# Earlier scan-input loads and split output-gather waits in the first (pool and S5) layer, with setup scratch moved and weight preparation reordered

A Trainium2 kernel in raw Bass, reviewed for correctness before it was run.

## The reference

~~~python
import math
import jax, jax.numpy as jnp
from jax import lax
import numpy as np
D_MODEL = 1024
BATCH = 1
SEQ = 512
DEPTH = 2
CHUNK = 64
QBLOCK = 128
EPS = 1e-6
ADA_STD = 0.2
D_FF = 4 * D_MODEL
MIX_A = D_MODEL // 2
POOL_WINDOWS = (2, 4, 8, 16)
POOL_GROUPS = len(POOL_WINDOWS)
POOL_CH = MIX_A // POOL_GROUPS
MIX_B = D_MODEL - MIX_A
SSM_GROUP = 16
SSM_GROUPS = MIX_B // SSM_GROUP
SSM_STATE = 64
DT_MIN = 1e-3
DT_MAX = 1e-1
HEAD_DIM = 64
C_HEADS = (D_MODEL // 2) // HEAD_DIM
D_HEADS = (D_MODEL // 2) // HEAD_DIM
C_W = C_HEADS * HEAD_DIM
D_W = D_HEADS * HEAD_DIM
IDX_HEADS = 8
IDX_DIM = 64
IDX_SCALE = (IDX_HEADS ** -0.5) * (IDX_DIM ** -0.5)
TOPK_MAX = 256
IN_CD_WIDTHS = (C_W, C_W, C_W, IDX_HEADS * IDX_DIM, IDX_DIM, IDX_HEADS, D_W, D_W, D_W)
IN_CD = sum(IN_CD_WIDTHS)
N_EVEN = (DEPTH + 1) // 2
N_ODD = DEPTH // 2
kernel_name = "hybrid_pool_s5_dsa_stickbreak_trunk"
def _rmsnorm(x, g):
    xf = x.astype(jnp.float32)
    y = xf * lax.rsqrt(jnp.mean(xf * xf, axis=-1, keepdims=True) + EPS)
    return (y * g.astype(jnp.float32)).astype(x.dtype)
def _modulate(x, c, g, w, b):
    m = (c @ w + b)[:, None, :]
    shift, scale, gate = jnp.split(m, 3, axis=-1)
    h = _rmsnorm(x, g) * (1.0 + scale) + shift
    return h, 1.0 + gate
def _to_blocks(a):
    b, l = a.shape[:2]
    return jnp.moveaxis(a.reshape(b, l // QBLOCK, QBLOCK, *a.shape[2:]), 1, 0)
def _from_blocks(a):
    a = jnp.moveaxis(a, 0, 1)
    return a.reshape(a.shape[0], a.shape[1] * a.shape[2], -1)
def _pool_mixer(u, w_pool, scale):
    bsz, L, _ = u.shape
    ug = u.astype(jnp.float32).reshape(bsz, L, POOL_GROUPS, POOL_CH)
    cs = jnp.concatenate([jnp.zeros((bsz, 1, POOL_GROUPS, POOL_CH), jnp.float32),
                          jnp.cumsum(ug, axis=1)], axis=1)
    t = jnp.arange(L)
    pooled = []
    for g, win in enumerate(POOL_WINDOWS):
        lo = jnp.maximum(t + 1 - win, 0)
        cnt = jnp.minimum(t + 1, win).astype(jnp.float32)
        pooled.append((cs[:, 1:, g] - cs[:, lo, g]) / cnt[None, :, None])
    p = jnp.stack(pooled, axis=2) - ug
    y = jnp.einsum('blgc,gcd->blgd', p, w_pool.astype(jnp.float32))
    return (y.reshape(bsz, L, MIX_A) * scale.astype(jnp.float32)).astype(u.dtype)
def _ssm_combine(e1, e2):
    a1r, a1i, b1r, b1i = e1
    a2r, a2i, b2r, b2i = e2
    return (a2r * a1r - a2i * a1i,
            a2r * a1i + a2i * a1r,
            a2r * b1r - a2i * b1i + b2r,
            a2r * b1i + a2i * b1r + b2i)
def _s5_mixer(u, lam_re, lam_im, log_dt, b_re, b_im, c_re, c_im, d_skip, w_glu, b_glu):
    bsz, L, _ = u.shape
    f32 = jnp.float32
    ug = u.astype(f32).reshape(bsz, L, SSM_GROUPS, SSM_GROUP)
    lr, li = lam_re.astype(f32), lam_im.astype(f32)
    dt = jnp.exp(log_dt.astype(f32))[:, None]
    mag = jnp.exp(lr * dt)
    ar, ai = mag * jnp.cos(li * dt), mag * jnp.sin(li * dt)
    den = lr * lr + li * li
    zr = ((ar - 1.0) * lr + ai * li) / den
    zi = (ai * lr - (ar - 1.0) * li) / den
    br, bi = b_re.astype(f32), b_im.astype(f32)
    bbr = zr[..., None] * br - zi[..., None] * bi
    bbi = zr[..., None] * bi + zi[..., None] * br
    xr = jnp.einsum('blgc,gpc->blgp', ug, bbr)
    xi = jnp.einsum('blgc,gpc->blgp', ug, bbi)
    a_r = jnp.broadcast_to(ar, (1, L, SSM_GROUPS, SSM_STATE))
    a_i = jnp.broadcast_to(ai, (1, L, SSM_GROUPS, SSM_STATE))
    _, _, hr, hi = lax.associative_scan(_ssm_combine, (a_r, a_i, xr, xi), axis=1)
    y = (jnp.einsum('gcp,blgp->blgc', c_re.astype(f32), hr)
         - jnp.einsum('gcp,blgp->blgc', c_im.astype(f32), hi)
         + d_skip.astype(f32).reshape(SSM_GROUPS, SSM_GROUP) * ug)
    y = jax.nn.gelu(y.reshape(bsz, L, MIX_B))
    y = y * jax.nn.sigmoid(y @ w_glu.astype(f32) + b_glu.astype(f32))
    return y.astype(u.dtype)
def _alibi_slopes(n_heads):
    return jnp.exp2(-8.0 * jnp.arange(1, n_heads + 1, dtype=jnp.float32) / n_heads)
def _dsa_mixer(q, k, v, qi, ki, wi):
    L = q.shape[1]
    topk = min(TOPK_MAX, L // 4)
    key_chunk = jnp.arange(L) // CHUNK
    slopes = _alibi_slopes(C_HEADS)
    nb = L // QBLOCK
    def step(args):
        qb, qib, wib, t0 = args
        t = t0 + jnp.arange(QBLOCK)
        q_chunk = t // CHUNK
        adm = key_chunk[None, :] <= q_chunk[:, None]
        rel = jax.nn.relu(jnp.einsum('bqhd,bsd->bqhs', qib, ki))
        score = jnp.einsum('bqhs,bqh->bqs', rel, wib) * IDX_SCALE
        score = jnp.where(adm[None], score, -jnp.inf)
        _, sel = lax.top_k(score, topk)
        valid = (sel // CHUNK) <= q_chunk[None, :, None]
        kg = jax.vmap(lambda kb, ib: kb[ib])(k, sel)
        vg = jax.vmap(lambda vb, ib: vb[ib])(v, sel)
        logits = jnp.einsum('bqhd,bqkhd->bhqk', qb, kg) * (HEAD_DIM ** -0.5)
        dist = jnp.abs(t[None, :, None] - sel).astype(jnp.float32)
        logits = logits - slopes[None, :, None, None] * dist[:, None]
        logits = jnp.where(valid[:, None], logits, -jnp.inf)
        p = jax.nn.softmax(logits, axis=-1)
        return jnp.einsum('bhqk,bqkhd->bqhd', p, vg)
    out = lax.map(step, (_to_blocks(q), _to_blocks(qi), _to_blocks(wi),
                         jnp.arange(nb, dtype=jnp.int32) * QBLOCK))
    return _from_blocks(out)
def _stick_breaking_mixer(q, k, v):
    L = q.shape[1]
    pos = jnp.arange(L)
    nb = L // QBLOCK
    def step(args):
        qb, t0 = args
        t = t0 + jnp.arange(QBLOCK)
        z = jnp.einsum('bqhd,bshd->bhqs', qb, k) * (HEAD_DIM ** -0.5)
        causal = (pos[None, :] < t[:, None])[None, None]
        log_keep = jnp.where(causal, jax.nn.log_sigmoid(-z), 0.0)
        after = lax.cumsum(log_keep, axis=3, reverse=True) - log_keep
        w = jnp.where(causal, jnp.exp(jax.nn.log_sigmoid(z) + after), 0.0)
        return jnp.einsum('bhqs,bshd->bqhd', w, v)
    out = lax.map(step, (_to_blocks(q), jnp.arange(nb, dtype=jnp.int32) * QBLOCK))
    return _from_blocks(out)
def _ab_mixer(h, w_in, w_out, pool_w, pool_scale, lam_re, lam_im, log_dt,
              b_re, b_im, c_re, c_im, d_skip, w_glu, b_glu):
    proj = h @ w_in
    ua, ub = proj[..., :MIX_A], proj[..., MIX_A:]
    ya = _pool_mixer(ua, pool_w, pool_scale)
    yb = _s5_mixer(ub, lam_re, lam_im, log_dt, b_re, b_im, c_re, c_im, d_skip, w_glu, b_glu)
    return jnp.concatenate([ya, yb], axis=-1) @ w_out
def _cd_mixer(h, w_in, w_out):
    bsz, L, _ = h.shape
    f32 = jnp.float32
    proj = (h @ w_in).astype(f32)
    offs = np.cumsum(IN_CD_WIDTHS)[:-1].tolist()
    qc, kc, vc, qi, ki, wi, qd, kd, vd = jnp.split(proj, offs, axis=-1)
    hd = lambda a, n: a.reshape(bsz, L, n, -1)
    oc = _dsa_mixer(hd(qc, C_HEADS), hd(kc, C_HEADS), hd(vc, C_HEADS),
                    hd(qi, IDX_HEADS), ki, wi)
    od = _stick_breaking_mixer(hd(qd, D_HEADS), hd(kd, D_HEADS), hd(vd, D_HEADS))
    y = jnp.concatenate([oc, od], axis=-1).astype(h.dtype)
    return y @ w_out
def _sq_relu_mlp(h, w1, w2):
    a = jax.nn.relu(h @ w1)
    return (a * a) @ w2
def setup_inputs(seed: int = 0) -> dict:
    key = jax.random.key(seed)
    ks = jax.random.split(key, 26)
    f32 = jnp.float32
    nrm = lambda k, shape, s: jax.random.normal(k, shape, f32) * s
    D = D_MODEL
    G, P, C = SSM_GROUPS, SSM_STATE, SSM_GROUP
    return {
        "x": nrm(ks[0], (BATCH, SEQ, D), 1.0),
        "c": nrm(ks[1], (BATCH, D), 1.0),
        "norm_g": 1.0 + nrm(ks[2], (DEPTH, 2, D), 0.1),
        "ada_w": nrm(ks[3], (DEPTH, 2, D, 3 * D), ADA_STD * D ** -0.5),
        "ada_b": nrm(ks[4], (DEPTH, 2, 3 * D), 0.01),
        "mlp_w1": nrm(ks[5], (DEPTH, D, D_FF), D ** -0.5),
        "mlp_w2": nrm(ks[6], (DEPTH, D_FF, D), D_FF ** -0.5),
        "ab_w_in": nrm(ks[7], (N_EVEN, D, MIX_A + MIX_B), D ** -0.5),
        "ab_w_out": nrm(ks[8], (N_EVEN, MIX_A + MIX_B, D), (MIX_A + MIX_B) ** -0.5),
        "pool_w": nrm(ks[9], (N_EVEN, POOL_GROUPS, POOL_CH, POOL_CH), POOL_CH ** -0.5),
        "pool_scale": 1.0 + nrm(ks[10], (N_EVEN, MIX_A), 0.1),
        "ssm_lam_re": -0.5 + nrm(ks[11], (N_EVEN, G, P), 0.01),
        "ssm_lam_im": jnp.pi * jnp.arange(P, dtype=f32) + nrm(ks[12], (N_EVEN, G, P), 0.01),
        "ssm_log_dt": jax.random.uniform(ks[13], (N_EVEN, G), f32, math.log(DT_MIN), math.log(DT_MAX)),
        "ssm_b_re": nrm(ks[14], (N_EVEN, G, P, C), (2 * C) ** -0.5),
        "ssm_b_im": nrm(ks[15], (N_EVEN, G, P, C), (2 * C) ** -0.5),
        "ssm_c_re": nrm(ks[16], (N_EVEN, G, C, P), (2 * P) ** -0.5),
        "ssm_c_im": nrm(ks[17], (N_EVEN, G, C, P), (2 * P) ** -0.5),
        "ssm_d": nrm(ks[18], (N_EVEN, MIX_B), 1.0),
        "glu_w": nrm(ks[19], (N_EVEN, MIX_B, MIX_B), MIX_B ** -0.5),
        "glu_b": nrm(ks[20], (N_EVEN, MIX_B), 0.01),
        "cd_w_in": nrm(ks[21], (N_ODD, D, IN_CD), D ** -0.5),
        "cd_w_out": nrm(ks[22], (N_ODD, C_W + D_W, D), (C_W + D_W) ** -0.5),
        "final_g": 1.0 + nrm(ks[23], (D,), 0.1),
    }
def reference(x, c, norm_g, ada_w, ada_b, mlp_w1, mlp_w2, ab_w_in, ab_w_out, pool_w, pool_scale,
              ssm_lam_re, ssm_lam_im, ssm_log_dt, ssm_b_re, ssm_b_im, ssm_c_re, ssm_c_im, ssm_d,
              glu_w, glu_b, cd_w_in, cd_w_out, final_g):
    for i in range(DEPTH):
        j = i // 2
        h, gate = _modulate(x, c, norm_g[i, 0], ada_w[i, 0], ada_b[i, 0])
        if i % 2 == 0:
            y = _ab_mixer(h, ab_w_in[j], ab_w_out[j], pool_w[j], pool_scale[j],
                          ssm_lam_re[j], ssm_lam_im[j], ssm_log_dt[j], ssm_b_re[j], ssm_b_im[j],
                          ssm_c_re[j], ssm_c_im[j], ssm_d[j], glu_w[j], glu_b[j])
        else:
            y = _cd_mixer(h, cd_w_in[j], cd_w_out[j])
        x = x + gate * y
        h, gate = _modulate(x, c, norm_g[i, 1], ada_w[i, 1], ada_b[i, 1])
        x = x + gate * _sq_relu_mlp(h, mlp_w1[i], mlp_w2[i])
    return _rmsnorm(x, final_g)
_drawn_inputs = setup_inputs
def setup_inputs(seed=0):
    import zlib
    import numpy as np
    out = dict(_drawn_inputs(seed))
    spreads = {}
    factors = {'ssm_lam_re': 64.0,
     'ssm_b_re': 3.076,
     'ssm_b_im': 3.373,
     'ssm_c_re': 3.248,
     'ssm_c_im': 3.056,
     'glu_b': 25.979}
    for name, (base, spread) in spreads.items():
        noise = np.random.default_rng([zlib.crc32(name.encode()), seed]).standard_normal(out[name].shape)
        drawn = base * np.exp(spread * noise) if base else spread * noise
        out[name] = __import__('jax').numpy.asarray(drawn.astype(out[name].dtype))
    for name, factor in factors.items():
        out[name] = (out[name] * factor).astype(out[name].dtype)
    return out
~~~

## The kernel before

This version passed the check below.

Parts that the change does not touch are left out, as marked.

~~~python
import math
import concourse.bass as bass
from concourse import mybir
ALU = mybir.AluOpType
ACT = mybir.ActivationFunctionType
F32 = mybir.dt.float32
F32R = mybir.dt.float32r
I32 = mybir.dt.int32
AX_X = mybir.AxisListType.X
P = 128
D = 1024
L = 512
KC = D // P
NB = L // P
FF = 4 * D
SQ = KC - 1
SLOT = 256
QUARTERS = 4
QT = FF // QUARTERS // P
EPS = 1e-6
CHUNK = 64
HALF = D // 2
G, S, C = 32, 64, 16
RUN = P // C
NRUN = L // RUN
GT = G // 2
WINDOWS = (2, 4, 8, 16)
PAD = 16
H, HD = 8, 64
TOPK = 128
IDX_SCALE = (8 ** -0.5) * (64 ** -0.5)
SLOPES = [2.0 ** (-8.0 * (h + 1) / H) for h in range(H)]
UNSEEN = -1.0e30
TAKEN = -3.0e38
FAR = 1.0e30
ADA_Q = 3 * D // 4
ADA_RING = 3
ADA_FIRST = 10
def trunk(nc, x, c, norm_g, ada_w, ada_b, mlp_w1, mlp_w2, ab_w_in, ab_w_out, pool_w, pool_scale,
          ssm_lam_re, ssm_lam_im, ssm_log_dt, ssm_b_re, ssm_b_im, ssm_c_re, ssm_c_im, ssm_d,
          glu_w, glu_b, cd_w_in, cd_w_out, final_g, out):
    cursor = [(nc.sbuf_base + 63) // 64 * 64]
    def place(name, shape, dt=F32, offset=None):
        size = 4 * math.prod(shape[1:])
        if offset is None:
            offset = cursor[0]
            cursor[0] += (size + 31) // 32 * 32
        return nc.alloc_sbuf_tensor_at(name, shape, dt, offset=offset)
    xT = place("xT", [P, KC, L])
    h_at = cursor[0]
    h_hi = place("h_hi", [P, KC, L], F32R)
    h_lo = place("h_lo", [P, KC, L], F32R)
    raw = [place(f"w_raw{i}", [P, 8, SLOT]) for i in range(2)]
    w_at = cursor[0]
    w_hi = [place(f"w_hi{i}", [P, 8, SLOT], F32R) for i in range(2)]
    w_lo = [place(f"w_lo{i}", [P, 8, SLOT], F32R) for i in range(2)]
    ada_ring_at = cursor[0]
    ada_ring = place("ada_ring", [P, ADA_RING, ADA_Q])
    ada_acc = place("ada_acc", [P, ADA_Q])
    ident = place("ident", [P, P])
    ones = place("ones", [P, P])
    pa = place("pa", [P, P])
    pb = place("pb", [P, 72])
    mods = place("mods", [P, 4, 24])
    eps_t = place("eps_t", [P, 8])
    recip = place("recip", [P, PAD])
    small = place("small", [P, 64])
    wi_t = place("wi_t", [P, NB, 8])
    work = [place(f"work{i}", [P, L + PAD]) for i in range(2)]
    work_b_at = cursor[0]
    work += [place(f"work{i}", [P, L + PAD]) for i in (2, 3)]
    ada_acc_b = place("ada_acc_b", [P, ADA_Q], F32, offset=work_b_at)
    sumsq = place("sumsq", [P, L])
    rstd = place("rstd", [P, L])
    pool_w_t = place("pool_w_t", [P, 4, P])
    arena = cursor[0]
    def lay(at, name, shape, dt=F32):
        t = place(name, shape, dt, offset=at[0])
        at[0] += (4 * math.prod(shape[1:]) + 31) // 32 * 32
        return t
    ada_first = place("ada_first", [P, ADA_FIRST, ADA_Q], F32, offset=w_at)
    at = [h_at]
    x_nat = lay(at, "x_nat", [P, NB, D])
    g_tmp = lay(at, "g_tmp", [P, GT, RUN + 1, C])
    raw_a = lay(at, "raw_a", [P, P])
    raw_c = lay(at, "raw_c", [KC, P])
    raw_b = lay(at, "raw_b", [48, P])
    raw_dt2 = lay(at, "raw_dt2", [GT, 2])
    raw_dt = lay(at, "raw_dt", [GT, P])
    c_nat = [lay(at, f"c_nat{i}", [P, 4, 2, S]) for i in range(2)]
    assert at[0] <= h_at + 2 * 4 * KC * L
    at = [arena]
    f_at = arena
    f_re = lay(at, "f_re", [P, GT, RUN, C])
    f_im = lay(at, "f_im", [P, GT, RUN, C])
    at[0] += 512
    g_re = lay(at, "g_re", [P, GT, RUN + 1, C])
    g_ni = lay(at, "g_ni", [P, GT, RUN + 1, C])
    toep = lay(at, "toep", [P, G, P])
    e_at = at[0]
    e_re = lay(at, "e_re", [P, GT, P])
    e_im = lay(at, "e_im", [P, GT, P])
    u_at = at[0]
    u_run = lay(at, "u_run", [P, G, NRUN])
    rot_c = lay(at, "rot_c", [P, GT, NRUN])
    rot_s = lay(at, "rot_s", [P, GT, NRUN])
    assert at[0] <= nc.sbuf_usable_end, (at[0], nc.sbuf_usable_end)
    at = [f_at]
    ub = lay(at, "ub", [P, 4, RUN, NRUN])
    kr = place("kr", [2 * C, GT, P], F32, offset=at[0])
    ua = lay(at, "ua", [P, 4, L + PAD])
    at = [f_at]
    b_re = lay(at, "b_re", [P, GT, 2, NRUN])
    b_im = place("b_im", [P, GT, 2, NRUN], F32, offset=h_at + 4 * KC * L + 2 * KC * L)
    y_act = place("y_act", [P, 4, L], F32, offset=f_at)
    at = [e_at]
    s_re = lay(at, "s_re", [P, GT, NRUN])
    s_im = lay(at, "s_im", [P, GT, NRUN])
    s_t1 = lay(at, "s_t1", [P, GT, NRUN])
    s_t2 = lay(at, "s_t2", [P, GT, NRUN])
    sq_x = place("sq_x", [P, 4, L], F32, offset=e_at + 8192)
    f_tmp = place("f_tmp", [P, GT, RUN, C], F32, offset=e_at)
    y_run = place("y_run", [P, G, NRUN], F32, offset=e_at)
    at = [e_at]
    yg_hi = lay(at, "yg_hi", [P, 4, L], F32R)
    yg_lo = lay(at, "yg_lo", [P, 4, L], F32R)
    y_t = place("y_t", [P, 4, L], F32, offset=u_at)
    gate_t = place("gate_t", [P, 4, L], F32, offset=u_at)
    cat_f = place("cat_f", [P, 4, L], F32, offset=u_at + 8192)
    at = [u_at]
    sm = lay(at, "sm", [P, 32, GT])
    pw_re = lay(at, "pw_re", [P, GT, RUN + 1])
    pw_im = lay(at, "pw_im", [P, GT, RUN + 1])
    pw_ni = lay(at, "pw_ni", [P, GT, RUN + 1])
    cb = [lay(at, f"cb{i}", [P, GT, C]) for i in range(2)]
    bb = [lay(at, f"bb{i}", [P, GT, C]) for i in range(2)]
    assert at[0] <= u_at + 8192
    at = [u_at + 8192]
    bz = [lay(at, f"bz{i}", [P, GT, C]) for i in range(2)]
    bd = [lay(at, f"bd{i}", [P, GT, 2 * C]) for i in range(2)]
    skip = lay(at, "skip", [2 * C, GT])
    fold = lay(at, "fold", [2 * C, C])
    skip_d = lay(at, "skip_d", [2 * C, GT, C])
    assert at[0] <= u_at + 16384
    at = [arena]
    a_hi = lay(at, "a_hi", [P, QT, L], F32R)
    a_lo = lay(at, "a_lo", [P, QT, L], F32R)
    ada_l1_ring = lay(at, "ada_l1_ring", [P, 16, ADA_Q])
    assert at[0] <= nc.sbuf_usable_end, (at[0], nc.sbuf_usable_end)
    at = [arena]
    qk = {}
    for name in ("qd", "kd", "vd", "qc", "kc", "vc"):
        qk[name] = lay(at, name, [P, 4, L])
    sel_at = [0, P, P + 2 * P, P + 2 * P + 3 * P]
    dsel = lay(at, "dsel", [P, sum((i + 1) * P for i in range(NB))])
    tri = lay(at, "tri", [P, P])
    idx_at = at[0]
    qi_t = lay(at, "qi_t", [P, 4, L])
    ki_t = lay(at, "ki_t", [P, L])
    dist = lay(at, "dist", [P, L])
    sc_at = [0, 0, 2 * P, 5 * P]
    score = lay(at, "score", [P, 9 * P])
    at = [idx_at]
    W1 = sum((NB - j) * P for j in range(NB))
    z_at = [0, 4 * P, 7 * P, 9 * P]
    z_sb = [lay(at, f"z_sb{i}", [P, W1]) for i in range(2)]
    sp_sb = [lay(at, f"sp_sb{i}", [P, W1]) for i in range(2)]
    pT = lay(at, "pT", [P, NB, L])
    assert at[0] <= nc.sbuf_usable_end, (at[0], nc.sbuf_usable_end)
    p_at = [0, P, 3 * P, 6 * P]
    wi_row = place("wi_row", [8, L], F32, offset=ada_ring_at)
    probs_b = place("probs_b", [P, 10 * P], F32, offset=ada_ring_at)
    def probs(step, i):
        if step % 2:
            return probs_b[:, p_at[i]:p_at[i] + (i + 1) * P]
        return work[i][:, 0:(i + 1) * P]
    y_out = place("y_out", [P, NB, D], F32, offset=arena)
    psum = nc.alloc_psum_tensor("psum", [P, 8 * L], F32)
    bank = [psum[:, i * L:(i + 1) * L] for i in range(8)]
    u_dram = nc.dram_tensor("u_scratch", (HALF, L), F32, kind="Internal").ap()
    y_dram = nc.dram_tensor("y_scratch", (HALF, L), F32, kind="Internal").ap()
    def sem(name):
        return nc.alloc_semaphore(name)
    def cols(w, c0, n=SLOT):
        return w.rearrange("(k p) n -> p k n", p=P)[:, :, c0:c0 + n]
    slots = []
    AB_IN = len(slots)
    slots += [cols(ab_w_in[0], c0) for c0 in (HALF, HALF + SLOT, 0, SLOT)]
    GLU = len(slots)
    slots += [glu_w[0].rearrange("(k p) n -> p k n", p=P)]
    AB_OUT = len(slots)
    slots += [cols(ab_w_out[0], c0) for c0 in range(0, D, SLOT)]
    MLP = [len(slots)]
    slots += [None] * (8 * QUARTERS)
    CD_IN = len(slots)
    CD = dict(qc=0, kc=512, vc=1024, qi=1536, ki=2048, wi=2112, qd=2120, kd=2632, vd=3144)
    cd_order = ["qi", "ki", "qd", "kd", "vd", "qc", "kc", "vc"]
    cd_slots = []
    for name in cd_order:
        for half in range(1 if name == "ki" else 2):
            cd_slots.append((name, half))
            slots.append(None if name == "ki" else cols(cd_w_in[0], CD[name] + half * SLOT))
    KI = CD_IN + cd_slots.index(("ki", 0))
    CD_OUT = len(slots)
    slots += [cols(cd_w_out[0], c0) for c0 in range(0, D, SLOT)]
    MLP.append(len(slots))
    slots += [None] * (8 * QUARTERS)
    NSLOT = len(slots)
    INDEX = [(i, h) for i in range(1, NB) for h in range(8)]
    INDEX_GROUP = 4
# ... lines 211 to 228 left out
    for n in range(NSLOT):
        first_tile.append(len(drains))
        for _ in range(tiles_of[n]):
            by_dve = AB_OUT <= n < AB_OUT + 4 or CD_OUT <= n < CD_OUT + 4 or \
                any(m <= n < m + 32 and (n - m) % 8 >= 4 for m in MLP)
            drained[by_dve] += 1
# ... lines 235 to 272 left out
    dve_n = [0]
    pool_own = sem("pool_own")
    pool_n = [0]
    setup_act = sem("setup_act")
    setup_dve = sem("setup_dve")
    powers = sem("powers")
    c_ready = sem("c_ready")
    bd_ready = sem("bd_ready")
    g_ready = sem("g_ready")
    f_ready = sem("f_ready")
    mats_ps = sem("mats_ps")
    mats_out = sem("mats_out")
    kr_ready = sem("kr_ready")
    toep_zero = sem("toep_zero")
    toep_in = sem("toep_in")
    rot_ready = sem("rot_ready")
    ub_ready = sem("ub_ready")
    u_out = sem("u_out")
    ada_l1 = [sem(f"ada_l1_in{i}") for i in range(8)]
    c_in = sem("c_in")
    c_ps = sem("c_ps")
    cn_in = sem("cn_in")
    x_squared = sem("x_squared")
    sq_ready = sem("sq_ready")
    u_in = sem("u_in")
    ua_pad = sem("ua_pad")
    ua_ready = sem("ua_ready")
    pooled = sem("pooled")
    pool_ps = sem("pool_ps")
    pool_free = sem("pool_free")
    inj_ps = sem("inj_ps")
    inj_read = sem("inj_read")
    states = sem("states")
    y_ps = sem("y_ps")
    y_copied = sem("y_copied")
    y_out_s = sem("y_out_s")
    y_in = sem("y_in")
    gelu_hi = sem("gelu_hi")
    gelu_lo = sem("gelu_lo")
    gate_act = sem("gate_act")
    cat_mid = sem("cat_mid")
    cat_hi = sem("cat_hi")
    cat_ready = sem("cat_ready")
    l1_consts = sem("l1_consts")
    wi_ps = sem("wi_ps")
    wi_ready = sem("wi_ready")
    idx_ps = sem("idx_ps")
    idx_rel = sem("idx_rel")
    idx_acc = sem("idx_acc")
    dsel_ready = sem("dsel_ready")
    proj = sem("proj_copied")
    z_ps = sem("z_ps")
    z_copied = sem("z_copied")
    z_abs = sem("z_abs")
    z_soft = sem("z_soft")
    sp_diag = sem("sp_diag")
    sp_ready = sem("sp_ready")
    r_ps = sem("r_ps")
    r_used = sem("r_used")
    w_exp = sem("w_exp")
    w_ready = sem("w_ready")
    o_ps = sem("o_ps")
    o_free = sem("o_free")
    s_ps = sem("s_ps")
    s_used = sem("s_used")
    max_ready = sem("max_ready")
    p_exp = sem("p_exp")
    p_ready = sem("p_ready")
    t_ps = sem("t_ps")
    t_copied = sem("t_copied")
    oc_ps = sem("oc_ps")
    fin_t = sem("fin_t")
    fin_ps = sem("fin_ps")
# ... lines 346 to 353 left out
    ADA_STEPS = 8 * 4
    ADA_EARLY = 8 * 3
    ADA_PE = 8
# ... lines 357 to 361 left out
    def _(sp):
# ... lines 363 to 368 left out
        sp.dma_start(raw_b[12:16, :], rows(glu_b[0])).then_inc(small_in, 16)
        def load(n, src, q=None):
            if n >= 2:
                sp.wait_ge(lo_ready, n - 1 + (0 if q is None else 8 * q))
            dst = raw[n % 2][:, :, :]
            if n == GLU:
                dst = dst.rearrange("p a b -> p (a b)").rearrange("p (k n) -> p k n", k=4)
            sp.dma_start(dst, src).then_inc(raw_in[n % 2], 16)
        def load_ada(e):
            u = e // 8
            if e < ADA_EARLY:
                r, buf, signal = ADA_FIRST, ada_first, ada_in0
            else:
                r, buf, signal = ADA_RING, ada_ring, ada_in
            at_ = e if e < ADA_EARLY else e - ADA_EARLY
            if at_ >= r:
                if e - r < ADA_PE:
                    sp.wait_ge(ada_used_pe, e - r + 1)
                else:
                    sp.wait_ge(ada_used, e - r + 1 - ADA_PE)
            sp.dma_start(buf[:, at_ % r, :], ada_src(u // 4, u % 4, e % 8)).then_inc(signal[at_ % r], 16)
        ada_next = [0]
        def more_ada(count):
            for _ in range(count):
                load_ada(ada_next[0])
                ada_next[0] += 1
        more_ada(2)
        sp.dma_start(x_nat[:, :, :], x[0].rearrange("(t p) d -> p t d", p=P)).then_inc(x_in, 16)
        more_ada(12)
        load(0, slots[0])
        more_ada(ADA_EARLY - 14)
        load(1, slots[1])
        load(2, slots[2])
        sp.wait_ge(kr_ready, 1)
        sp.wait_ge(toep_zero, 1)
        for m in range(RUN):
            for g2 in range(2):
                sp.dma_start(
                    toep[m * C:(m + 1) * C, :, :].rearrange("c (t g) n -> c g t n", g=2)[
                        :, g2, :, (RUN - 1 - m) * C:],
                    kr[g2 * C:(g2 + 1) * C, :, 0:(m + 1) * C]).then_inc(toep_in, 16)
        more_ada(ADA_RING)
        load(3, slots[3])
        more_ada(8 - ADA_RING)
        load(GLU, slots[GLU])
        load(AB_OUT, slots[AB_OUT])
        more_ada(16)
        more_ada(8)
        load(AB_OUT + 1, slots[AB_OUT + 1])
        more_ada(4)
        load(AB_OUT + 2, slots[AB_OUT + 2])
        more_ada(4)
        load(AB_OUT + 3, slots[AB_OUT + 3])
        assert ada_next[0] == 2 * ADA_STEPS
        sp.wait_ge(cat_ready, 8)
        def quarter(layer, q):
            n0 = MLP[layer]
            for i in range(8):
                load(n0 + i, w1_src(layer, q, i) if i < 4 else w2_src(layer, q, i - 4), q)
                if layer == 0:
                    for e in (2 * i, 2 * i + 1):
                        sp.wait_ge(ada_used, 2 * ADA_STEPS - ADA_PE - 16 + e + 1 + 16 * q)
                        sp.dma_start(ada_l1_ring[:, e, :], ada_src(2 + e // 8, q, e % 8))\
                          .then_inc(ada_l1[i], 16)
        with sp.Fori(0, QUARTERS) as q:
            quarter(0, q)
        for n in range(CD_IN, MLP[1]):
            if n == KI:
                sp.wait_ge(lo_ready, n - 1)
                for c0, src, w in ((0, CD["ki"], HD), (HD, CD["ki"], HD), (2 * HD, CD["wi"], 8)):
                    sp.dma_start(raw[n % 2][:, :, c0:c0 + w], cols(cd_w_in[0], src, w))\
                      .then_inc(raw_in[n % 2], 16)
            else:
                load(n, slots[n])
        with sp.Fori(0, QUARTERS) as q:
            quarter(1, q)
        for k in range(KC):
            sp.wait_ge(fin_copied, k + 1)
            sp.dma_start(out[0].rearrange("(t p) d -> p t d", p=P)[:, :, k * P:(k + 1) * P],
# ... lines 448 to 450 left out
    def _(pool):
# ... lines 452 to 507 left out
        pool.wait_ge(ua_pad, 1)
        for ct in range(4):
            pool.wait_ge(act_drain, drains[first_tile[AB_IN + 2] + ct][1])
            if ct:
                pool.wait_ge(pooled, ct)
            u = ua[:, ct, :]
            src, step = u, 1
            for r in range(ct + 1):
                settle()
                dst = work[r % 2][:, :]
                own(pool.tensor_tensor(dst[:, PAD:], src[:, PAD:], src[:, PAD - step:PAD + L - step],
                                       ALU.add))
                src, step = dst, 2 * step
            win = WINDOWS[ct]
            settle()
            own(pool.tensor_tensor(src[:, PAD:PAD + win], src[:, PAD:PAD + win], recip[:, 0:win],
# ... lines 524 to 527 left out
        for k in range(SQ):
            d = drains[first_tile[AB_OUT] + k]
            square_tile(k, lambda: pool.wait_ge(dve_drain, d[1]))
        normalise()
# ... lines 532 to 585 left out
    def _(act):
# ... lines 587 to 605 left out
        act.dma_start(pool_w_t[:, :, :], pool_w[0].rearrange("g c d -> c g d")).then_inc(poolw_in, 16)
        def prep(n, q=None):
            m, over = n, 0
            if q is not None:
# ... lines 610 to 615 left out
        act.wait_ge(params, 1)
        act.activation(sm[:, 0, :], pb[:, 56:72], ACT.Exp).then_inc(setup_act, 1)
        act.wait_ge(setup_dve, 1)
        act.activation(sm[:, 4, :], sm[:, 1, :], ACT.Exp).then_inc(setup_act, 1)
        act.activation(sm[:, 5, :], sm[:, 1, :], ACT.Exp, scale=float(RUN)).then_inc(setup_act, 1)
        act.activation(sm[:, 6, :], sm[:, 3, :], ACT.Sin).then_inc(setup_act, 1)
        act.activation(sm[:, 7, :], sm[:, 3, :], ACT.Sin, scale=0.5).then_inc(setup_act, 1)
        for k in range(KC):
            act.wait_ge(xT_ps, k + 1)
# ... lines 625 to 627 left out
            act.activation(sq_x[:, k % 4, :], bank[k % 4], ACT.Square).then_inc(x_squared, 1)
        norms = [0]
        def norm_rstd(last_tile=None):
            norms[0] += 1
            if last_tile is not None:
                act.wait_ge(dve_drain, drains[last_tile][1])
                act.activation(work[2][:, 0:L], xT[:, KC - 1, :], ACT.Square).then_inc(last_square, 1)
            act.wait_ge(norm_sum, norms[0])
            own(act.activation(rstd[:, :], bank[6], ACT.Ln, scale=1.0 / D, bias=eps_t[:, 0:1]))
            settle()
            act.activation(rstd[:, :], rstd[:, :], ACT.Exp, scale=-0.5).then_inc(rstd_ready, 1)
        def modulate(a):
            act.wait_ge(mods_ready, a + 1)
            for k in range(KC):
                act.wait_ge(xn_ready, 8 * a + k + 1)
                act.activation(h_hi[:, k, :], work[k % 2][:, 0:L], ACT.Identity,
                               scale=mods[:, a, 8 + k:9 + k], bias=mods[:, a, k:k + 1]).then_inc(hh_ready, 1)
        norm_rstd()
        for i in range(8):
            act.wait_ge(mats_ps, i + 1)
            dst = (e_re, e_im)[i // 4][:, (i % 4) * 4:(i % 4) * 4 + 4, :]
            act.activation(dst.rearrange("p t n -> p (t n)"), bank[4 + i % 2], ACT.Copy).then_inc(mats_out, 1)
        for i in range(8, 12):
            act.wait_ge(mats_ps, i + 1)
            t = (i - 8) * 4
            act.activation(kr[:, t:t + 4, :].rearrange("p t n -> p (t n)"), bank[4 + i % 2][0:2 * C, :],
                           ACT.Copy).then_inc(mats_out, 1)
        act.wait_ge(ada_used_pe, ADA_PE)
        act.wait_ge(ada_used, ADA_EARLY - ADA_PE)
        prep(0)
        modulate(0)
        def copy_tile(t, dst, src=None, **kw):
            act.wait_ge(tile_done, t + 1)
            act.activation(dst, bank[t % 4] if src is None else src, ACT.Copy, **kw).then_inc(act_drain, 1)
        def u_by_runs():
            act.wait_ge(u_out, 16 * 4)
            act.wait_ge(rot_ready, 1)
            for m in range(RUN):
                j = RUN - 1 - m
                act.dma_start(u_run[m * C:(m + 1) * C, :, :],
                              u_dram.rearrange("(g c) t -> c g t", c=C)[:, :, j * NRUN:(j + 1) * NRUN])\
                   .then_inc(u_in, 16)
        for n in range(AB_IN, GLU):
            prep(n + 1)
            if n == AB_IN + 2:
                u_by_runs()
            for r in range(2):
                t = first_tile[n] + r
                if n < AB_IN + 2:
                    ct = 2 * (n - AB_IN) + r
                    copy_tile(t, ub[:, ct, :, :], bank[t % 4].rearrange("p (k j) -> p j k", j=RUN))
                    act.wait_ge(act_drain, drains[t][1])
                    act.dma_start(u_dram[ct * P:(ct + 1) * P, :],
                                  ub[:, ct, :, :].rearrange("p j k -> p (j k)")).then_inc(u_out, 16)
                else:
                    act.wait_ge(toep_in, 16 * 2 * RUN)
                    copy_tile(t, ua[:, 2 * (n - AB_IN - 2) + r, PAD:])
        prep(AB_OUT)
        for half in range(2):
            for b in (2 * half, 2 * half + 1):
                act.wait_ge(y_ps, b + 1)
                act.activation(y_run[:, b * 8:b * 8 + 8, :].rearrange("p g k -> p (g k)"), bank[b],
                               ACT.Copy).then_inc(y_copied, 1)
            act.wait_ge(y_copied, 2 * half + 2)
            g0 = half * G // 2
            for i in range(RUN):
                act.dma_start(
                    y_dram.rearrange("(g c) t -> c g t", c=C)[:, g0:g0 + G // 2, i * NRUN:(i + 1) * NRUN],
                    y_run[i * C:(i + 1) * C, g0:g0 + G // 2, :]).then_inc(y_out_s, 16)
        act.wait_ge(y_out_s, 16 * 2 * RUN)
        for ct in range(4):
            act.dma_start(y_t[:, ct, :], y_dram[ct * P:(ct + 1) * P, :]).then_inc(y_in, 16)
        act.wait_ge(y_in, 16 * 4)
        for ct in range(4):
            own(act.activation(y_act[:, ct, :], y_t[:, ct, :], ACT.Gelu_apprx_tanh))
            settle()
            act.activation(yg_hi[:, ct, :], y_act[:, ct, :], ACT.Copy).then_inc(gelu_hi, 1)
        for g in range(4):
            act.wait_ge(pool_ps, g + 1)
            act.activation(h_hi[:, g, :], bank[4 + g], ACT.Identity, scale=pb[:, 16 + g:17 + g])\
               .then_inc(cat_hi, 1)
        for m in range(4):
            t = first_tile[GLU] + m
            act.wait_ge(tile_done, t + 1)
            act.activation(gate_t[:, m, :], bank[t % 4], ACT.Sigmoid, bias=pb[:, 20 + m:21 + m])\
               .then_inc(act_drain, 1)
        for m in range(4):
            act.wait_ge(cat_mid, m + 1)
            act.activation(h_hi[:, 4 + m, :], cat_f[:, m, :], ACT.Copy).then_inc(cat_hi, 1)
        for n in range(AB_OUT, MLP[0]):
            prep(n + 1)
        norm_rstd(first_tile[MLP[0]] - 1)
        modulate(1)
        def quarter(layer, q, last=False):
            n0, t0 = MLP[layer], first_tile[MLP[layer]]
            a0 = 32 * layer
            for i in range(8):
                if not (last and i == 7):
                    prep(n0 + i + 1, q)
                if i < 4:
                    for r in range(2):
                        t = 2 * i + r
                        act.wait_ge(tile_done, t0 + t + 1 + 16 * q)
                        if t >= 2:
                            act.wait_ge(a_ready, a0 + t - 1 + 8 * q)
                        act.activation(work[t % 2][:, 0:L], bank[(t0 + t) % 4], ACT.Relu)\
                           .then_inc(act_drain, 1)
                        act.wait_ge(act_drain, drains[t0 + t][1] + 8 * q)
                        act.activation(a_hi[:, t, :], work[t % 2][:, 0:L], ACT.Square)\
                           .then_inc(square_done, 1)
        with act.Fori(0, QUARTERS) as q:
# ... lines 739 to 749 left out
        for j, (name, half) in enumerate(cd_slots):
            n = CD_IN + j
            prep(n + 1)
            t0 = first_tile[n]
            if name == "ki":
# ... lines 755 to 812 left out
        for n in range(CD_OUT, MLP[1]):
            prep(n + 1)
        norm_rstd(first_tile[MLP[1]] - 1)
        modulate(3)
# ... lines 817 to 825 left out
    def _(dve):
# ... lines 827 to 841 left out
        def ada_step():
# ... lines 843 to 858 left out
            ins.then_inc(ada_used, 1)
        def ada_steps(count):
            for _ in range(count):
                ada_step()
# ... lines 863 to 880 left out
        DT, LRDT, TH, RED, MAG, MAG8, SIN, SINH, COS, AR, AI, DEN, RD, X1, X2, ZR, ZI, K_, CU, SU, \
            RC, RS = (0, 1, 2, 3, 4, 5, 6, 7, 8, 9, 10, 11, 12, 13, 14, 15, 16, 17, 18, 19, 20, 21)
        def v(i):
            return sm[:, i, :]
        lr, li = pb[:, 24:40], pb[:, 40:56]
        M, A, SB = ALU.mult, ALU.add, ALU.subtract
# ... lines 887 to 989 left out
        tt(f_re[:, :, :, :], f_re[:, :, :, :], ftmp, SB)
        ada_steps(2)
        tt(f_im[:, :, :, :], fb(bz[1]), fp(pw_re), M)
        ada_steps(2)
        tt(ftmp, fb(bz[0]), fp(pw_im), M)
        dve.tensor_tensor(f_im[:, :, :, :], f_im[:, :, :, :], ftmp, A).then_inc(f_ready, 1)
        ada_steps(12)
        ada_collect_early()
        ada_scale(0, 3)
        def prep(n, q=None):
            dve.wait_ge(hi_ready, n + 1 + (0 if q is None else 8 * q))
            w = 2 * HD + 8 if n == KI else SLOT
            dve.tensor_tensor(w_lo[n % 2][:, :, 0:w], raw[n % 2][:, :, 0:w],
                              w_hi[n % 2][:, :, 0:w].bitcast(F32), SB).then_inc(lo_ready, 1)
        prep(0)
        def modulate(a):
            for k in range(KC):
# ... lines 1007 to 1016 left out
        tt(skip_d[:, :, :], skip[:, :].unsqueeze(2).to_broadcast([2 * C, GT, C]),
           fold[:, :].unsqueeze(1).to_broadcast([2 * C, GT, C]), M)
        dve.tensor_tensor(kr[:, :, 0:C], kr[:, :, 0:C], skip_d[:, :, :], A).then_inc(kr_ready, 1)
        prep(1)
        tt(v(X1), v(COS), v(COS), M)
        tt(v(X2), v(SIN), v(SIN), M)
        tt(v(CU), v(X1), v(X2), SB)
        tt(v(SU), v(COS), v(SIN), M)
        ts(v(SU), v(SU), 2.0, None, M)
        def double():
            tt(v(X1), v(CU), v(CU), M)
            tt(v(X2), v(SU), v(SU), M)
            tt(v(SU), v(CU), v(SU), M)
            ts(v(SU), v(SU), 2.0, None, M)
            tt(v(CU), v(X1), v(X2), SB)
        double()
        double()
        own(dve.tensor_copy(v(RC), v(MAG8)))
        keep = small
        dve.wait_ge(kr_ready, 1)
        own(dve.memset(rot_c[:, :, 0:1], 1.0))
        own(dve.memset(rot_s[:, :, 0:1], 0.0))
        own(dve.tensor_copy(keep[:, 16:32], v(MAG8)))
        settle()
        m = 1
        while m < NRUN:
            cu = v(CU).unsqueeze(2).to_broadcast([P, GT, m])
            su = v(SU).unsqueeze(2).to_broadcast([P, GT, m])
            x1 = work[2][:, 0:GT * m].rearrange("p (t m) -> p t m", t=GT)
            x2 = work[3][:, 0:GT * m].rearrange("p (t m) -> p t m", t=GT)
            tt(x1, rot_c[:, :, 0:m], cu, M)
            tt(x2, rot_s[:, :, 0:m], su, M)
            tt(rot_c[:, :, m:2 * m], x1, x2, SB)
            tt(x1, rot_c[:, :, 0:m], su, M)
            tt(x2, rot_s[:, :, 0:m], cu, M)
            tt(rot_s[:, :, m:2 * m], x1, x2, A)
            if 2 * m < NRUN:
                double()
            m *= 2
            if m == 8:
                prep(2)
        dve.sem_inc(rot_ready, 1)
        prep(3)
        dve.wait_ge(toep_in, 16 * 2 * RUN)
        own(dve.memset(ua[:, :, 0:PAD], 0.0))
        settle()
        dve.sem_inc(ua_pad, 1)
        ada_steps(8)
        def flat(t):
            return t[:, :, :].rearrange("p t k -> p (t k)")
        xr, xi = psum[:, 4 * L:6 * L], psum[:, 6 * L:8 * L]
        dve.wait_ge(u_out, 64)
        own(dve.memset(b_re[:, :, :, :], 0.0))
        dve.wait_ge(inj_ps, 1)
        tt(flat(s_re), xr, flat(rot_c), M)
        tt(flat(s_t1), xi, flat(rot_s), M)
        tt(flat(s_im), xi, flat(rot_c), M)
        tt(flat(s_t2), xr, flat(rot_s), M)
        dve.sem_inc(inj_read, 1)
        tt(flat(s_re), flat(s_re), flat(s_t1), A)
        tt(flat(s_im), flat(s_im), flat(s_t2), SB)
        for s_ in (s_re, s_im):
            for t in range(GT):
                own(dve.tensor_tensor_scan(s_[:, t, :], keep[:, 16 + t:17 + t].to_broadcast([P, NRUN]),
                                           s_[:, t, :], 0.0, M, A))
        settle()
        dve.wait_ge(tile_done, first_tile[GLU])
        own(dve.memset(b_im[:, :, :, :], 0.0))
        def to_blocks(b, op, last=False):
            for g2 in range(2):
                part = slice(S * g2, S * g2 + S)
                ins = dve.tensor_tensor(b[part, :, g2, 1:], s_t1[part, :, 0:NRUN - 1],
                                        s_t2[part, :, 0:NRUN - 1], op)
                if last and g2 == 1:
                    settle()
                    ins.then_inc(states, 1)
                else:
                    own(ins)
            if not last:
                settle()
        tt(flat(s_t1), flat(s_re), flat(rot_c), M)
        tt(flat(s_t2), flat(s_im), flat(rot_s), M)
        to_blocks(b_re, SB)
        tt(flat(s_t1), flat(s_re), flat(rot_s), M)
        tt(flat(s_t2), flat(s_im), flat(rot_c), M)
        to_blocks(b_im, A, last=True)
        ada_collect(3)
        ada_gate(0, 4)
        ada_steps(8)
        prep(GLU)
        ada_steps(4)
        ada_collect(4)
        ada_steps(4)
        ada_collect(5)
        prep(AB_OUT)
        ada_steps(4)
        for ct in range(4):
            dve.wait_ge(gelu_hi, ct + 1)
            dve.tensor_tensor(yg_lo[:, ct, :], y_act[:, ct, :], yg_hi[:, ct, :].bitcast(F32), SB)\
               .then_inc(gelu_lo, 1)
        for g in range(4):
            dve.wait_ge(cat_hi, g + 1)
            dve.scalar_tensor_tensor(out=h_lo[:, g, :], in0=bank[4 + g], scalar=pb[:, 16 + g:17 + g],
                                     in1=h_hi[:, g, :].bitcast(F32), op0=M, op1=SB).then_inc(cat_ready, 1)
        ada_steps(4)
        for m in range(4):
            dve.wait_ge(act_drain, drains[first_tile[GLU] + m][1])
            dve.tensor_tensor(cat_f[:, m, :].rearrange("p (k j) -> p j k", j=RUN),
                              gate_t[:, m, :].rearrange("p (j k) -> p j k", j=RUN),
                              y_act[:, m, :].rearrange("p (j k) -> p j k", j=RUN), M).then_inc(cat_mid, 1)
        for m in range(4):
            dve.wait_ge(cat_hi, 4 + m + 1)
            dve.tensor_tensor(h_lo[:, 4 + m, :], cat_f[:, m, :], h_hi[:, 4 + m, :].bitcast(F32), SB)\
               .then_inc(cat_ready, 1)
        def residual(t, k, a, q=None):
            over = 0 if q is None else q
            dve.wait_ge(tile_done, t + 1 + 16 * over)
            dve.scalar_tensor_tensor(out=xT[:, k, :], in0=bank[t % 4], scalar=mods[:, a, 16 + k:17 + k],
                                     in1=xT[:, k, :], op0=M, op1=A).then_inc(dve_drain, 1)
        for i in range(4):
            n = AB_OUT + i
            prep(n + 1)
            for r in range(2):
                residual(first_tile[n] + r, 2 * i + r, 0)
            if i == 0:
                ada_collect(6)
                ada_scale(1, 7)
            if i < 2:
                ada_steps(4)
        ada_collect(7)
        ada_gate(1, 8)
        modulate(1)
        def quarter(layer, q, last=False):
            n0, t0 = MLP[layer], first_tile[MLP[layer]]
            a0 = 32 * layer
            for i in range(8):
                if not (last and i == 7):
                    prep(n0 + i + 1, q)
                if layer == 0:
                    for r in range(2):
                        e = 2 * i + r
# ... lines 1158 to 1237 left out
        for j, (name, half) in enumerate(cd_slots):
            n = CD_IN + j
            prep(n + 1)
            for r in range(2):
                index_scores(index_group(n, r))
# ... lines 1243 to 1294 left out
        for i in range(4):
            n = CD_OUT + i
            prep(n + 1)
            for r in range(2):
                residual(first_tile[n] + r, 2 * i + r, 2)
# ... lines 1300 to 1310 left out
    def _(pe):
# ... lines 1312 to 1489 left out
        for i in range(4):
            n = AB_OUT + i
            slot_ready(n)
            if i == 0:
# ... lines 1494 to 1633 left out
INPUTS = ["x", "c", "norm_g", "ada_w", "ada_b", "mlp_w1", "mlp_w2", "ab_w_in", "ab_w_out", "pool_w",
          "pool_scale", "ssm_lam_re", "ssm_lam_im", "ssm_log_dt", "ssm_b_re", "ssm_b_im", "ssm_c_re",
          "ssm_c_im", "ssm_d", "glu_w", "glu_b", "cd_w_in", "cd_w_out", "final_g"]
def kernel(**inputs):
# ... lines 1638 to 1642 left out
    for name in INPUTS:
        a = np.ascontiguousarray(inputs[name])
        arrays[f"in_{name}"] = a
        args.append(nc.dram_tensor(f"in_{name}", a.shape, mybir.dt.from_np(a.dtype),
                                   kind="ExternalInput").ap())
    out = nc.dram_tensor("out", (1, L, D), F32, kind="ExternalOutput")
# ... lines 1649 to 1652 left out
~~~

## The change

The change shortens the critical path of the S5 mixer. The setup scratch `sm` moves out of the bytes of `u_run` onto `sumsq`, so the by-runs load of `u` can start once `kr_ready` fires instead of after the rotation tables. The reload of `y` is split into halves, so the first two channel tiles can enter GELU while the second half is still in transit. Weight loads and the `prep` calls of slots 2, 3 and `AB_OUT` are reordered so that neither the loads nor the vector engine hold up the next matmul.

~~~diff
--- before.py
+++ after.py
@@ -70,8 +70,9 @@
     work_b_at = cursor[0]
     work += [place(f"work{i}", [P, L + PAD]) for i in (2, 3)]
     ada_acc_b = place("ada_acc_b", [P, ADA_Q], F32, offset=work_b_at)
     sumsq = place("sumsq", [P, L])
+    sm = place("sm", [P, 32, GT], F32, offset=cursor[0] - 4 * L)
     rstd = place("rstd", [P, L])
     pool_w_t = place("pool_w_t", [P, 4, P])
     arena = cursor[0]
     def lay(at, name, shape, dt=F32):
@@ -127,9 +128,8 @@
     y_t = place("y_t", [P, 4, L], F32, offset=u_at)
     gate_t = place("gate_t", [P, 4, L], F32, offset=u_at)
     cat_f = place("cat_f", [P, 4, L], F32, offset=u_at + 8192)
     at = [u_at]
-    sm = lay(at, "sm", [P, 32, GT])
     pw_re = lay(at, "pw_re", [P, GT, RUN + 1])
     pw_im = lay(at, "pw_im", [P, GT, RUN + 1])
     pw_ni = lay(at, "pw_ni", [P, GT, RUN + 1])
     cb = [lay(at, f"cb{i}", [P, GT, C]) for i in range(2)]
@@ -305,9 +305,9 @@
     states = sem("states")
     y_ps = sem("y_ps")
     y_copied = sem("y_copied")
     y_out_s = sem("y_out_s")
-    y_in = sem("y_in")
+    y_in = [sem(f"y_in{i}") for i in range(2)]
     gelu_hi = sem("gelu_hi")
     gelu_lo = sem("gelu_lo")
     gate_act = sem("gate_act")
     cat_mid = sem("cat_mid")
@@ -406,10 +406,10 @@
                 sp.dma_start(
                     toep[m * C:(m + 1) * C, :, :].rearrange("c (t g) n -> c g t n", g=2)[
                         :, g2, :, (RUN - 1 - m) * C:],
                     kr[g2 * C:(g2 + 1) * C, :, 0:(m + 1) * C]).then_inc(toep_in, 16)
+        load(3, slots[3])
         more_ada(ADA_RING)
-        load(3, slots[3])
         more_ada(8 - ADA_RING)
         load(GLU, slots[GLU])
         load(AB_OUT, slots[AB_OUT])
         more_ada(16)
@@ -660,18 +660,18 @@
             act.wait_ge(tile_done, t + 1)
             act.activation(dst, bank[t % 4] if src is None else src, ACT.Copy, **kw).then_inc(act_drain, 1)
         def u_by_runs():
             act.wait_ge(u_out, 16 * 4)
-            act.wait_ge(rot_ready, 1)
+            act.wait_ge(kr_ready, 1)
             for m in range(RUN):
                 j = RUN - 1 - m
                 act.dma_start(u_run[m * C:(m + 1) * C, :, :],
                               u_dram.rearrange("(g c) t -> c g t", c=C)[:, :, j * NRUN:(j + 1) * NRUN])\
                    .then_inc(u_in, 16)
         for n in range(AB_IN, GLU):
-            prep(n + 1)
             if n == AB_IN + 2:
                 u_by_runs()
+            prep(n + 1)
             for r in range(2):
                 t = first_tile[n] + r
                 if n < AB_IN + 2:
                     ct = 2 * (n - AB_IN) + r
@@ -693,13 +693,14 @@
             for i in range(RUN):
                 act.dma_start(
                     y_dram.rearrange("(g c) t -> c g t", c=C)[:, g0:g0 + G // 2, i * NRUN:(i + 1) * NRUN],
                     y_run[i * C:(i + 1) * C, g0:g0 + G // 2, :]).then_inc(y_out_s, 16)
-        act.wait_ge(y_out_s, 16 * 2 * RUN)
         for ct in range(4):
-            act.dma_start(y_t[:, ct, :], y_dram[ct * P:(ct + 1) * P, :]).then_inc(y_in, 16)
-        act.wait_ge(y_in, 16 * 4)
+            if ct % 2 == 0:
+                act.wait_ge(y_out_s, 16 * RUN * (ct // 2 + 1))
+            act.dma_start(y_t[:, ct, :], y_dram[ct * P:(ct + 1) * P, :]).then_inc(y_in[ct // 2], 16)
         for ct in range(4):
+            act.wait_ge(y_in[ct // 2], 16 * 2)
             own(act.activation(y_act[:, ct, :], y_t[:, ct, :], ACT.Gelu_apprx_tanh))
             settle()
             act.activation(yg_hi[:, ct, :], y_act[:, ct, :], ACT.Copy).then_inc(gelu_hi, 1)
         for g in range(4):
@@ -1052,9 +1053,9 @@
             tt(rot_s[:, :, m:2 * m], x1, x2, A)
             if 2 * m < NRUN:
                 double()
             m *= 2
-            if m == 8:
+            if m == 4:
                 prep(2)
         dve.sem_inc(rot_ready, 1)
         prep(3)
         dve.wait_ge(toep_in, 16 * 2 * RUN)
@@ -1107,19 +1108,18 @@
         ada_steps(4)
         ada_collect(4)
         ada_steps(4)
         ada_collect(5)
-        prep(AB_OUT)
-        ada_steps(4)
         for ct in range(4):
             dve.wait_ge(gelu_hi, ct + 1)
             dve.tensor_tensor(yg_lo[:, ct, :], y_act[:, ct, :], yg_hi[:, ct, :].bitcast(F32), SB)\
                .then_inc(gelu_lo, 1)
         for g in range(4):
             dve.wait_ge(cat_hi, g + 1)
             dve.scalar_tensor_tensor(out=h_lo[:, g, :], in0=bank[4 + g], scalar=pb[:, 16 + g:17 + g],
                                      in1=h_hi[:, g, :].bitcast(F32), op0=M, op1=SB).then_inc(cat_ready, 1)
-        ada_steps(4)
+        prep(AB_OUT)
+        ada_steps(8)
         for m in range(4):
             dve.wait_ge(act_drain, drains[first_tile[GLU] + m][1])
             dve.tensor_tensor(cat_f[:, m, :].rearrange("p (k j) -> p j k", j=RUN),
                               gate_t[:, m, :].rearrange("p (j k) -> p j k", j=RUN),
~~~

## The check

The check is the build for the chip, then a run in the instruction-level simulator with its race detector on. The run must end, and the outputs must be finite and agree with the reference within bounds. The ways it can end:

A. it passes
B. a data race: two accesses to the same memory (SBUF, PSUM or DRAM) that nothing orders, a PSUM bank conflict among them
C. a semaphore race: a wait that different increments can meet, or an increment or clear that is not ordered with a wait and can change what the wait sees
D. deadlock or hang: instructions wait on each other for ever, whether the build finds the cycle, the simulator stops, or the run times out
E. NaN or inf turns up in an output or on the way
F. wrong values: finite, but they differ from the reference by more than the check allows
G. a read of memory that was never written or still holds another tile's data, or an access out of bounds
H. the build refuses the kernel: no space, an operand or instruction that the hardware rules do not allow, or a check of the builder such as low-precision accumulation
I. the chip stops the program with an error

## The review, before the run

**`sm` on `sumsq`.** `offset=cursor[0] - 4 * L` is exactly the start of `sumsq`. The sizes agree: 32·16·4 = 2048 bytes = 4·L.
- `sm` is live from the first Exp to the last `v(CU)`/`v(SU)` read before `rot_ready`. The scan uses the copy in `small`.
- The second norm's use of `sumsq` follows `dve_drain` of AB_OUT, long after that.
- The open point is norm 0, whose summing code is not shown. ACT squares x into `sq_x` there, so `sumsq` may well be unused. Some risk remains.

**`u_run` after `kr_ready`.** Without `sm`, the first 8192 bytes at `u_at` hold only `pw_*`, `cb` and `bb`.
- Their readers feed f, g and bd. The `kr` matrices depend on g and bd, and `kr_ready` follows DVE's last change to `kr`.
- `rot_c` and `rot_s` start at `u_at + 8192`, so the rotation loop no longer meets the DMA.
- `u_out` is still awaited in full (64). Safe.

**Slot order.**
- `load(3)` needs `lo_ready` 2, which is DVE `prep(1)` just after `kr_ready`. The three ring loads it overtakes have no wait.
- ACT's `u_by_runs` before `prep(3)` waits only on its own DMAs and `kr_ready`.
- `prep(2)` at `m == 4` still runs exactly once. It needs ACT's `prep(2)`, which does not depend on the rotation loop.
- No cycle found.

**`prep(AB_OUT)` moved.**
- Steps 48–55 still finish before `cat_f`.
- SP's `load(AB_OUT + 1)` needs only `prep(GLU)`. `load(AB_OUT + 2)` needs `prep(AB_OUT)`, which comes before the residual loop.
- The ring loads up to e = 55 need steps only up to 52. Safe.

**`y_in`.** It is now two semaphores with two DMAs each, and each is awaited at its full 32. Safe, provided no hidden line uses the old name.

**`y_out_s`: the place that deserves least trust.** RUN is 8. Each `half` issues 8 DMAs of `y_run` to `y_dram`, all with `.then_inc(y_out_s, 16)`. That gives 128 per half and 256 in all.
- Both halves are issued before the `ct` loop begins. Nothing between them waits for the first half's DMAs to complete: the second half waits only on `y_ps` and `y_copied`.
- Then `act.wait_ge(y_out_s, 16 * RUN * (ct // 2 + 1))` waits for 128 at `ct == 0`, with up to 256 increments pending. The old wait asked for all 256 and was unambiguous.
- The value 128 can be made of first-half completions or of a mix with the second half. For example, seven DMAs of half 0 plus one of half 1 reach it.
- The Trainium skill's page "DMA: Bandwidth & Descriptors" says that DMA completion is not FIFO per issuing engine. It also says that two DMAs in flight on one semaphore can satisfy a wait before the earlier one has landed. Sharing ACT's queue is therefore no ordering.
- The reads that follow, `y_dram[ct * P:(ct + 1) * P, :]` for ct 0 and 1, need rows 0–255. Those rows are groups 0–15, written wholly by half 0. An early pass leaves a DRAM read unordered with its writer.
- The wait at `ct == 2` asks for 256 and is sound.
- The visible code otherwise avoids this pattern: `raw_in` is per slot, `ada_in` per ring entry, `ada_l1` per pair, and shared DMA counts such as `u_out` and `toep_in` are awaited in full. The repair is one `y_out_s` per half.

A race detector should object to the 128 wait itself. It might instead report the DRAM access. If it treats one queue as ordered, the run would pass with correct values.

**Shapes and numerics.** No arithmetic changes. The `y_in` index `ct // 2` matches the two-entry list.

Chances: A 0.19, B 0.13, C 0.60, D 0.02, E 0.01, F 0.02, G 0.01, H 0.01, I 0.01.

Forecast: C

## The result

The version failed with a semaphore race.

~~~text
SemaphoreRace: Activation (I-1313) waits for semaphore $188 y_out_s >= 128, which can be met by Activation (I-1291) (incremented it to 16), Activation (I-1292) (incremented it to 32), Activation (I-1293) (incremented it to 48), Activation (I-1294) (incremented it to 64), Activation (I-1295) (incremented it to 80), Activation (I-1296) (incremented it to 96), Activation (I-1297) (incremented it to 112), Activation (I-1298) (incremented it to 128) and also by Activation (I-1304) (incremented it to 144), Activation (I-1305) (incremented it to 160), Activation (I-1306) (incremented it to 176), Activation (I-1307) (incremented it to 192), Activation (I-1308) (incremented it to 208), Activation (I-1309) (incremented it to 224), Activation (I-1310) (incremented it to 240), Activation (I-1311) (incremented it to 256): on hardware the wait may pass after either.
~~~

## The repair

A later version passed the same check. Against the failing version:

~~~diff
--- before.py
+++ after.py
@@ -279,19 +279,18 @@
     c_ready = sem("c_ready")
     bd_ready = sem("bd_ready")
     g_ready = sem("g_ready")
     f_ready = sem("f_ready")
     mats_ps = sem("mats_ps")
     mats_out = sem("mats_out")
     kr_ready = sem("kr_ready")
     toep_zero = sem("toep_zero")
     toep_in = sem("toep_in")
-    rot_ready = sem("rot_ready")
     ub_ready = sem("ub_ready")
     u_out = sem("u_out")
     ada_l1 = [sem(f"ada_l1_in{i}") for i in range(8)]
     c_in = sem("c_in")
     c_ps = sem("c_ps")
     cn_in = sem("cn_in")
     x_squared = sem("x_squared")
     sq_ready = sem("sq_ready")
     u_in = sem("u_in")
@@ -299,19 +298,19 @@
     ua_ready = sem("ua_ready")
     pooled = sem("pooled")
     pool_ps = sem("pool_ps")
     pool_free = sem("pool_free")
     inj_ps = sem("inj_ps")
     inj_read = sem("inj_read")
     states = sem("states")
     y_ps = sem("y_ps")
     y_copied = sem("y_copied")
-    y_out_s = sem("y_out_s")
+    y_out_s = [sem(f"y_out{i}") for i in range(2)]
     y_in = [sem(f"y_in{i}") for i in range(2)]
     gelu_hi = sem("gelu_hi")
     gelu_lo = sem("gelu_lo")
     gate_act = sem("gate_act")
     cat_mid = sem("cat_mid")
     cat_hi = sem("cat_hi")
     cat_ready = sem("cat_ready")
     l1_consts = sem("l1_consts")
     wi_ps = sem("wi_ps")
@@ -687,22 +686,22 @@
             for b in (2 * half, 2 * half + 1):
                 act.wait_ge(y_ps, b + 1)
                 act.activation(y_run[:, b * 8:b * 8 + 8, :].rearrange("p g k -> p (g k)"), bank[b],
                                ACT.Copy).then_inc(y_copied, 1)
             act.wait_ge(y_copied, 2 * half + 2)
             g0 = half * G // 2
             for i in range(RUN):
                 act.dma_start(
                     y_dram.rearrange("(g c) t -> c g t", c=C)[:, g0:g0 + G // 2, i * NRUN:(i + 1) * NRUN],
-                    y_run[i * C:(i + 1) * C, g0:g0 + G // 2, :]).then_inc(y_out_s, 16)
+                    y_run[i * C:(i + 1) * C, g0:g0 + G // 2, :]).then_inc(y_out_s[half], 16)
         for ct in range(4):
             if ct % 2 == 0:
-                act.wait_ge(y_out_s, 16 * RUN * (ct // 2 + 1))
+                act.wait_ge(y_out_s[ct // 2], 16 * RUN)
             act.dma_start(y_t[:, ct, :], y_dram[ct * P:(ct + 1) * P, :]).then_inc(y_in[ct // 2], 16)
         for ct in range(4):
             act.wait_ge(y_in[ct // 2], 16 * 2)
             own(act.activation(y_act[:, ct, :], y_t[:, ct, :], ACT.Gelu_apprx_tanh))
             settle()
             act.activation(yg_hi[:, ct, :], y_act[:, ct, :], ACT.Copy).then_inc(gelu_hi, 1)
         for g in range(4):
             act.wait_ge(pool_ps, g + 1)
             act.activation(h_hi[:, g, :], bank[4 + g], ACT.Identity, scale=pb[:, 16 + g:17 + g])\
@@ -1050,19 +1049,18 @@
             tt(rot_c[:, :, m:2 * m], x1, x2, SB)
             tt(x1, rot_c[:, :, 0:m], su, M)
             tt(x2, rot_s[:, :, 0:m], cu, M)
             tt(rot_s[:, :, m:2 * m], x1, x2, A)
             if 2 * m < NRUN:
                 double()
             m *= 2
             if m == 4:
                 prep(2)
-        dve.sem_inc(rot_ready, 1)
         prep(3)
         dve.wait_ge(toep_in, 16 * 2 * RUN)
         own(dve.memset(ua[:, :, 0:PAD], 0.0))
         settle()
         dve.sem_inc(ua_pad, 1)
         ada_steps(8)
         def flat(t):
             return t[:, :, :].rearrange("p t k -> p (t k)")
         xr, xi = psum[:, 4 * L:6 * L], psum[:, 6 * L:8 * L]
~~~

## Which parts matter

Each of these was run through the same check:

- only the part of the repair at lines 1059 to 1059 (from `dve.sem_inc(rot_ready, 1)`) of the failing version: failed with a semaphore race, as before
- the repair without its part at lines 288 to 288 (from `rot_ready = sem("rot_ready")`) of the failing version: passed the check

## Why

**The fault.** The change replaced one full wait on `y_out_s` with two waits, the first at half the count. Both halves of the output gather still increment the same semaphore.

In the `half` loop, each trip issues `RUN` = 8 DMAs from `y_run` to `y_dram`, each ending in `.then_inc(y_out_s, 16)`. That is 8 · 16 = 128 per half and 256 in all. Before the second half issues its DMAs, the scalar engine waits on `y_ps` and `y_copied`. Neither wait tells it that the first half's DMAs have completed.

After the loop comes `act.wait_ge(y_out_s, 16 * RUN * (ct // 2 + 1))`. At `ct == 0` this asks for 128, and at that moment all sixteen DMAs may be in flight.

The tool message has the same shape. I-1291 to I-1298 are eight increments, listed as reaching 128. I-1304 to I-1311 are eight more, listed from 144 to 256. I-1313 waits for 128, which the tool says can be met by the first group "and also by" the second.

The listed values follow issue order, but completions need not. Seven DMAs of half 0 and one of half 1 also make 128. The loads that follow for `ct` 0 and 1 read `y_dram` rows 0 to 255. These are groups 0 to 15, all written by half 0, so an early pass would let a load run before one of its writers has landed.

The old line, `act.wait_ge(y_out_s, 16 * 2 * RUN)`, asked for the whole 256. Only all sixteen DMAs can produce that, so it was unambiguous. The same holds for the wait at `ct == 2` in the failing version.

**The repair.** Three places act together:
- `y_out_s = [sem(f"y_out{i}") for i in range(2)]`
- `.then_inc(y_out_s[half], 16)`
- `act.wait_ge(y_out_s[ct // 2], 16 * RUN)`

Each semaphore now receives exactly 128 in all, from the eight DMAs of one half. A wait for 128 can be met only when all eight have completed. This is a cure: the loads for `ct` 0 and 1 are ordered behind the writers of their rows, and those for `ct` 2 and 3 behind the other half. The early start on the first half is kept.

**What has nothing to do with it.** The repair also drops `rot_ready`.
- Removing only `dve.sem_inc(rot_ready, 1)` failed with the same kind of race, so that line does not cure it.
- The repair with the allocation `rot_ready = sem("rot_ready")` left in passed, so removing the allocation is not needed.

`rot_ready` had already lost its visible waiter when `u_by_runs` moved to `kr_ready`, so this looks like tidying.

**Not settled.** The three `y_out_s` parts were not run alone, nor was the repair with the `rot_ready` increment kept. The smallest part of this repair that the code supports as a cure is the three `y_out_s` edits, not run by themselves. Whether the checker would also have reported the `y_dram` access as a data race is not shown.

## On a chip

It could do harm on a chip: the wait may pass while a first-half DMA is still writing, and `y_t` would then take stale bytes of `y_dram` into the GELU, giving wrong values without an error. This rests on the Trainium skill's page "DMA: Bandwidth & Descriptors", which says that completion is not FIFO per issuing engine and that two DMAs in flight on one semaphore can satisfy a wait before the earlier one has landed. No run above shows it on a chip or says how often it would happen.

## The review in hindsight

The review was right and chose the right letter. The deciding step was to compare the wait's value with everything that could be pending: "The value 128 can be made of first-half completions or of a mix with the second half." It checked that nothing between the halves waits for completion, and it noted that the old wait for 256 was unambiguous. It also proposed the repair that was later made, one `y_out_s` per half.

The other suspicions it raised, such as norm 0's use of `sumsq`, are answered by the repaired version, which keeps those parts of the change and passed.

One small omission: it did not remark that `rot_ready` was left with an increment and no visible waiter. The runs show that removing this increment alone does not cure the failure.

## What to carry to other kernels

When one full wait on a shared DMA semaphore is split into partial waits, count the increments that may be pending at each new wait. A threshold below the pending total can be met by a mix of DMAs, because DMAs from one engine need not complete in issue order. Give each group that is awaited separately while DMAs of another group may be pending its own semaphore and wait for that group's full total. A wait for the total of every DMA issued on the semaphore cannot be met by such a mix; check that no other increment of it can be pending at that wait.
